# A change to a kernel

A Trainium2 kernel in raw Bass. Each change is traced through the code before it is run; then its result is given, and at the end why.

## The inputs

From the reference program:

~~~python
D_MODEL = 1024
BATCH = 1
SEQ = 512
DEPTH = 2
HEAD_DIM = 64
CHUNK = 64
MIX_HALF = D_MODEL // 2
N_EVEN = (DEPTH + 1) // 2
N_ODD = DEPTH // 2
NORM_EPS = 1e-6
RWKV_HEADS = MIX_HALF // HEAD_DIM
RWKV_DECAY_RANK = 64
RWKV_ICLR_RANK = 64
RWKV_GATE_RANK = 128
RWKV_IN = 3 * MIX_HALF + RWKV_DECAY_RANK + RWKV_ICLR_RANK + RWKV_GATE_RANK
RWKV_GN_EPS = 64e-5
RWKV_DECAY_SCALE = float(np.exp(-0.5))
GLA_HEADS = 4
GLA_DV = MIX_HALF // GLA_HEADS
GLA_DK = GLA_DV // 2
GLA_KEY = GLA_HEADS * GLA_DK
GLA_GATE_RANK = 16
GLA_GATE_NORM = 16.0
GLA_IN = 2 * GLA_KEY + MIX_HALF + GLA_GATE_RANK + MIX_HALF
HGRN_HEADS = 4
HGRN_DV = MIX_HALF // HGRN_HEADS
HGRN_DK = HGRN_DV // 2
HGRN_KEY = HGRN_HEADS * HGRN_DK
HGRN_IN = 2 * HGRN_KEY + 2 * MIX_HALF
SSD_HEADS = MIX_HALF // HEAD_DIM
SSD_GROUPS = 2
SSD_STATE = 64
SSD_CONV = 4
SSD_XBC = MIX_HALF + 2 * SSD_GROUPS * SSD_STATE
SSD_IN = MIX_HALF + SSD_XBC + SSD_HEADS
EVEN_IN = RWKV_IN + GLA_IN
ODD_IN = HGRN_IN + SSD_IN
~~~

The reference program's inputs, by name, type and shape:

~~~text
x: float32 [1, 512, 1024]
c: float32 [1, 1024]
norm_gain: float32 [2, 2, 1024]
w_ada: float32 [2, 1024, 6144]
b_ada: float32 [2, 6144]
w_in_even: float32 [1, 1024, 3344]
w_in_odd: float32 [1, 1024, 2824]
w_out: float32 [2, 1024, 1024]
a_mu: float32 [1, 1792]
a_w0: float32 [1, 512]
a_w_up: float32 [1, 64, 512]
a_a0: float32 [1, 512]
a_a_up: float32 [1, 64, 512]
a_g_up: float32 [1, 128, 512]
a_k_k: float32 [1, 512]
a_k_a: float32 [1, 512]
a_r_k: float32 [1, 8, 64]
a_ln_gain: float32 [1, 512]
a_ln_bias: float32 [1, 512]
b_alpha_up: float32 [1, 16, 256]
b_alpha_bias: float32 [1, 256]
b_norm_gain: float32 [1, 128]
c_lb: float32 [2, 256]
c_norm_gain: float32 [1, 128]
d_conv_w: float32 [1, 4, 768]
d_conv_b: float32 [1, 768]
d_dt_bias: float32 [1, 8]
d_a_log: float32 [1, 8]
d_skip: float32 [1, 8]
d_norm_gain: float32 [1, 512]
w_router: float32 [1024, 16]
router_bias: float32 [16]
w_gate: float32 [2, 16, 1024, 512]
w_up: float32 [2, 16, 1024, 512]
w_down: float32 [2, 16, 512, 1024]
final_gain: float32 [1024]
~~~

## The kernel

This version passes the check below. Parts that the changes do not touch are left out, as marked.

~~~python
from contextlib import ExitStack
import concourse.bass as bass
from concourse import mybir
F32 = mybir.dt.float32
I32 = mybir.dt.int32
ALU = mybir.AluOpType
ACT = mybir.ActivationFunctionType
AX_X = mybir.AxisListType.X
P = 128
D = 1024
T = 512
KD = D // P
NT = T // P
# ... lines 14 to 19 left out
E = 16
GRP = 4
FE = 512
MAX_BLOCKS = 24
BIG = 1e30
RING = 3
SLOT = 8 * 512
ROWS1 = [("a_mu", 14), ("a_w0", 4), ("a_a0", 4), ("a_k_k", 4), ("a_k_a", 4), ("a_r_k", 4), ("a_ln_gain", 4),
         ("a_ln_bias", 4), ("b_alpha_bias", 2), ("b_norm_gain", 1), ("c_lb", 4), ("c_norm_gain", 1),
         ("d_conv_w", 24), ("d_conv_b", 6), ("d_norm_gain", 4), ("final_gain", 8)]
ROWS2 = [("b_ada", 96), ("norm_gain", 32)]
# ... lines 31 to 47 left out
def zone(tensor, start, end):
    place = [start]
    def take(*shape):
        n = 1
        for size in shape:
            n *= size
        ap = tensor[:, place[0]:place[0] + n]
        place[0] += n
        assert place[0] <= end
        if len(shape) == 2:
            ap = ap.rearrange("p (a b) -> p a b", b=shape[1])
        if len(shape) == 3:
            ap = ap.rearrange("p (a b c) -> p a b c", b=shape[1], c=shape[2])
        return ap
    return take, place
def bc(ap, n, at):
    u = ap.unsqueeze(at)
    shape = list(u.shape)
    shape[at] = n
    return u.to_broadcast(shape)
def trunk(nc, A, out):
    h_dram = nc.dram_tensor("h_rows", [T, D], F32, kind="Internal").ap()
    y_dram = nc.dram_tensor("expert_rows", [MAX_BLOCKS * P, D], F32, kind="Internal").ap()
    COL = columns()
    PLAN = chunk_plan()
    with ExitStack() as ctx:
# ... lines 74 to 76 left out
        def sem(name):
            if name not in made:
                made[name] = ctx.enter_context(nc.semaphore(name))
            return made[name]
        PS = ctx.enter_context(nc.psum_tensor("banks", [P, 8, 512], F32))
# ... lines 82 to 86 left out
        y_ = sb("y_features", KD * T)
        y = y_[:, :].rearrange("p (k t) -> p k t", t=T)
        work = sb("work", 20992)
        KEEP = 7168
        cst, _ = zone(sb("constants", 128 * 19 + 1024), 0, 128 * 19 + 1024)
        ident = cst(P)
# ... lines 93 to 103 left out
        small, _ = zone(sb("small", 3608), 0, 3608)
# ... lines 105 to 122 left out
        lbt = small(12)
# ... lines 124 to 135 left out
        idx_tok = sb("idx_tok", MAX_BLOCKS + 2, I32)
# ... lines 137 to 146 left out
        def slot_w(kind, l, i):
            if kind == "in":
                return sum(w for _, w in IN_PIECES[l][i])
# ... lines 150 to 152 left out
        def arrived(eng, key):
            n = where[key]
            eng.wait_ge(slot_loaded[n % RING], 16 * sum(key is not None for key in PLAN[n % RING:n + 1:RING]))
# ... lines 156 to 167 left out
        ring2 = [work[:, 4096 * i:4096 * (i + 1)] for i in range(3)]
        mo, mo_at = zone(work, 3 * 4096, 20992)
        xg = mo(2, D)
        xTb = mo(8, P)
        sgt = mo(FE)
        actb = mo(FE)
        aT = mo(4, P)
        yb = mo(D)
        ro, _ = zone(work, mo_at[0], 20480)
        moe_w = []
        for j in range(2):
# ... lines 179 to 185 stand in the diff
        r2 = ro(NT, 8)
        gs = ro(NT, GRP)
        gm = ro(NT, GRP)
        m1 = ro(NT)
        idc = ro(NT, E)
        oh = ro(2, NT * E)
        both = ro(NT, E)
        gk = ro(2, NT)
        gsum = ro(NT)
        rank = ro(NT, E)
        cnt = ro(E)
        nov = ro(E)
        ove = ro(E)
        over = ro(E)
        qq = ro(NT, E)
        q0 = ro(NT, E)
        blk = ro(NT, E)
        rin = ro(NT, E)
# ... lines 204 to 206 left out
        ohb = ro(MAX_BLOCKS)
        ohr = ro(P)
        tabf = ro(32)
        la, la_at = zone(work, KEEP, 20992)
# ... lines 211 to 221 left out
        lrms = work[:, KEEP:KEEP + 4 * T].rearrange("p (a b) -> p a b", b=T)
        kz, _ = zone(work, 0, KEEP)
# ... lines 224 to 228 left out
        rz, rz_at = zone(work, KEEP, 20992)
# ... lines 230 to 234 left out
        uz, _ = zone(work, rz_at[0] - 2048, rz_at[0])
# ... lines 236 to 239 left out
        ez, _ = zone(ring, 0, 2 * SLOT)
        SGA, CS, EB, KK, KT, KA, BE, B1, ALP, RHO = [[take(m, P) for take in (ez, rz)]
                                                     for m in (8, 4, 4, 4, 4, 4, 4, 4, 8, 8)]
        SG = [ap[:, 0:4, :] for ap in SGA]
        AA = [ap[:, 4:8, :] for ap in SGA]
# ... lines 245 to 253 left out
        sz, _ = zone(work, 0, KEEP)
# ... lines 255 to 265 left out
        sw, _ = zone(work, KEEP, 20992)
# ... lines 267 to 280 left out
        def pairs_of(eng, l):
            return eng.value_load(table[0:1, 30 + l:31 + l], min_val=8, max_val=MAX_BLOCKS // 2)
        def further_pairs(eng, l):
            return eng.value_load(table[0:1, 26 + l:27 + l], min_val=7, max_val=MAX_BLOCKS // 2 - 1)
        PARTS = ("gate", "up", "down")
        w_loaded = [[sem(f"l{l}_{w}_{j}_loaded") for j in ("even", "odd") for w in PARTS]
                    for l in range(DEPTH)]
        gathered = [[sem(f"l{l}_{j}_rows_gathered") for j in ("even", "odd")] for l in range(DEPTH)]
# ... lines 289 to 308 left out
        def act_blocks(l, n):
            return sum(b[3] in WITH_ACT for b in BLOCKS[0][:NB[0] if l else n]) + \
                (sum(b[3] in WITH_ACT for b in BLOCKS[1][:n]) if l else 0)
        def chunk_blocks(l, i):
            return l * NB[0] + sum(b[0] <= i for b in BLOCKS[l])
# ... lines 314 to 323 left out
        half_place = [y_[:, 2048 * i:2048 * (i + 1)].rearrange("p (k n) -> p k n", n=256) for i in range(2)]
        half_acc = [acc.rearrange("p a b -> p (a b)")[:, 256 * i:256 * (i + 1)] for i in range(4)]
        block = ctx.enter_context(nc.Block())
# ... lines 327 to 335 stand in the diff
            def load(n):
                if PLAN[n] == ("out", 0, 1):
                    sp.wait_ge(sem("rwkv_done"), NT - 1)
                if n >= RING and PLAN[n - RING] is not None:
                    kind, l, i = PLAN[n - RING]
                    if kind == "ada":
                        sp.wait_ge(sem("ada_used"), 12 * l + i + 1)
                    elif kind == "in":
                        sp.wait_ge(sem("proj_done"), chunk_blocks(l, i))
                    else:
                        sp.wait_ge(sem("outproj_done"), 8 * l + 4 * (i + 1))
                kind, l, i = PLAN[n]
                dst, src = ring_ap(PLAN[n]), w_src(PLAN[n])
                if kind == "in" and len(IN_PIECES[l][i]) == 2:
                    (_, w), (c2, w2) = IN_PIECES[l][i]
                    sp.dma_start(dst[:, :, w:w + w2], A["w_in_even"][0].rearrange("(k p) n -> p k n", p=P)
                                 [:, :, c2:c2 + w2]).then_inc(sem("second_piece_loaded"), 16)
                    dst = dst[:, :, 0:w]
                sp.dma_start(dst, src).then_inc(slot_loaded[n % RING], 16)
            ws = [A["w_gate"], A["w_up"], A["w_down"]]
            n = 0
            for l in range(DEPTH):
# ... lines 358 to 367 left out
                sp.wait_ge(sem("outproj_done"), 8 * (l + 1))
                sp.wait_ge(sem("x_ready"), 9 * l + 1)
                for j in range(2):
                    for i in range(3):
                        sp.dma_start(moe_w[j][i], ws[i][l, j].rearrange("(k p) n -> p k n", p=P))\
                          .then_inc(w_loaded[l][3 * j + i], 16)
                sp.wait_ge(sem("table_ready"), l + 1)
                further = further_pairs(sp, l)
                with sp.Fori(0, further) as it:
                    for j in range(2):
                        e = sp.value_load(table[0:1, bass.ds(it * 2 + (j + 2), 1)], min_val=0, max_val=E - 1)
                        for i in range(3):
                            sp.wait_ge(sem(f"l{l}_{PARTS[i]}_done"), it * 2 + (j + 1))
                            src = ws[i][l][bass.ds(e, 1)].rearrange("o (k p) n -> p (o k) n", p=P)
                            sp.dma_start(moe_w[j][i], src).then_inc(w_loaded[l][3 * j + i], 16)
                sp.wait_ge(sem(f"l{l}_down_done"), further * 2 + 2)
                sp.sem_inc(sem("passed"), 1)
        @block.gpsimd
        def _(pool):
# ... lines 387 to 396 left out
            fill(ident, 0.0)
            keep_where(ident, 0, [[-1, P]], 1, ALU.not_equal, 1.0)
# ... lines 399 to 412 left out
            for hh in LV:
                for m, half, lo in ((lev_up.get(hh), 1, 0), (lev_lo.get(hh), 0, hh)):
# ... lines 415 to 417 left out
                    v = m.rearrange("p (n two h) -> p n two h", two=2, h=hh)[:, :, half, :]
# ... lines 419 to 425 left out
            for ap, n, mult in ((iota16, E, 0), (iota24, MAX_BLOCKS, 0), (iota128, P, 0), (pidx, 1, 1)):
                link(pool.iota(scratch_i[:, 0:n], pattern=[[1, n]], base=0, channel_multiplier=mult))
                link(pool.tensor_copy(ap, scratch_i[:, 0:n]))
# ... lines 429 to 435 stand in the diff
                if i >= 4:
                    pool.wait_ge(sem("half_summed"), i - 3)
# ... lines 438 to 442 left out
            for l in range(DEPTH):
# ... lines 444 to 458 left out
                with pool.Fori(0, further) as it:
                    for j in range(2):
                        gather(bass.ds(it * 2 + (j + 2), 1), j, it * 2 + (j + 1), it * 2 + (j + 3))
                gather(bass.ds(further * 2 + 2, 1), 0, further * 2 + 1, further * 2 + 3)
# ... lines 463 to 475 stand in the diff
            def link(ins):
                steps[0] += 1
                ins.then_inc(sem("act_order"), 1)
                act.wait_ge(sem("act_order"), steps[0])
            def sigmoid(ap, src):
                link(act.activation(ap, src, ACT.Exp, scale=-1.0))
                link(act.activation(ap, ap, ACT.Ln, bias=epsc[:, 3:4]))
                return act.activation(ap, ap, ACT.Exp, scale=-1.0)
            act.dma_start(work[0:KD, 4096 + 2 * P:4096 + 3 * P], A["c"][0].rearrange("(k p) -> k p", p=P)).then_inc(sem("c_loaded"), 16)
            act.dma_start(work[:, 0:4096].rearrange("p (a d) -> p a d", d=D),
# ... lines 486 to 491 left out
            for tile, rows in enumerate((ROWS1, ROWS2)):
                c = 0
                for name, k in rows:
                    act.dma_start(work[c:c + k, 4096 + tile * P:4096 + (tile + 1) * P],
                                 rows_of(name)).then_inc(sem("rows_loaded"), 16)
                    c += k
            act.wait_ge(sem("pool_const"), 1)
            act.wait_ge(sem("x_turned"), 1)
            sigmoid(cexp, PS[:, 5, 0:KD]).then_inc(sem("setup_exp"), 1)
# ... lines 501 to 504 left out
            act.dma_start(wr, A["w_router"].rearrange("(k p) e -> p k e", p=P)).then_inc(sem("params_loaded"), 16)
            act.dma_start(dtb, A["d_dt_bias"].to_broadcast([P, 8])).then_inc(sem("params_loaded"), 16)
# ... lines 507 to 520 stand in the diff
                    act.wait_ge(sem("x_ready" if n else "x_copied"), x_at(n, k))
                    act.activation(h[:, k, :], xT[:, k, :], ACT.Square).then_inc(sem("sq_ready"), 1)
                act.wait_ge(sem("ms_ready"), n + 1)
                link(act.activation(rs, PS[:, 6, :], ACT.Ln, bias=epsc[:, 0:1], scale=1.0 / D))
                act.activation(rs, rs, ACT.Exp, scale=-0.5).then_inc(sem("rstd_ready"), 1)
                if n < 4:
                    act.wait_ge(sem("amul_ready"), l + 1)
                for k in range(KD):
                    act.wait_ge(sem("xn_ready"), KD * n + k + 1)
                    if n < 4:
                        act.activation(h[:, k, :], h[:, k, :], ACT.Identity, scale=amul[:, l, place, k:k + 1],
                                       bias=mod[:, l, 24 * place + k:24 * place + k + 1]).then_inc(sem("h_ready"), 1)
                    else:
                        act.activation(h[:, k, :], h[:, k, :], ACT.Copy, scale=prm_col("final_gain", k))\
                           .then_inc(sem("h_ready"), 1)
            def projections(l):
                for n, (c, c0, w, kind, j) in enumerate(BLOCKS[l]):
# ... lines 538 to 548 left out
                    if l == 0 and n == 5:
                        act.wait_ge(sem("proj_copied"), 4)
                        link(act.activation(wad[0:64, :], wad[0:64, :], ACT.Tanh))
                        sigmoid(gdp, gdp).then_inc(sem("setup_exp"), 1)
                    if n in AFTER[l]:
                        attention(l, AFTER[l][n])
            def attention(l, step):
                level = step - LEVELS
                if step == LOGS and l == 0:
                    act.wait_ge(sem("log_pre"), 1)
                    link(act.activation(le, le, ACT.Exp))
# ... lines 560 to 563 left out
                elif step == SUMS or 0 <= level < lev_n - 1:
                    n = 0 if step == SUMS else level + 1
                    act.wait_ge(sem("lev_diff"), lev_n * l + n + 1)
                    act.activation(le, le, ACT.Exp).then_inc(sem("lev_exp"), 1)
                elif step == TILE_DECAYS:
                    act.wait_ge(sem("lev_ready"), (lev_n + 1) * (l + 1))
                    act.activation(le, lgf, ACT.Exp).then_inc(sem("tile_decay"), 1)
                    act.wait_ge(sem("end_keys"), 2 * l + 1)
                    act.activation(le, le, ACT.Exp).then_inc(sem("tile_decay"), 1)
                elif step == GATED:
# ... lines 574 to 576 left out
                    for hd in range(4):
# ... lines 578 to 580 left out
                        act.activation(lrms[:, hd, :], lrms[:, hd, :], ACT.Exp, scale=-0.5).then_inc(sem("o_rstd"), 1)
            def f2(ap):
                return ap.rearrange("p a b -> p (a b)")
            def front(t, piece):
                sga, sg, aa, cs, eb, b1 = (buffer[t % 2] for buffer in (SGA, SG, AA, CS, EB, B1))
                if piece == 0:
# ... lines 587 to 589 left out
                    for j in range(4):
                        act.activation(sg[:, j, :], PS[:, 6, j * P:(j + 1) * P], ACT.Exp, scale=-1.0,
                                       bias=negw0[:, j:j + 1])
                        ins = act.activation(aa[:, j, :], PS[:, 7, j * P:(j + 1) * P], ACT.Exp, scale=-1.0,
# ... lines 594 to 596 left out
                    act.activation(sga, sga, ACT.Exp, scale=-1.0).then_inc(sem("lora_exp"), 1)
                elif piece == 1:
# ... lines 599 to 602 left out
                    act.activation(eb, cs, ACT.Exp, scale=-RW)
                    link(act.activation(sg, sg, ACT.Exp, scale=-RW))
                    act.activation(cs, cs, ACT.Exp, scale=RW).then_inc(sem("decays_ready"), 1)
                elif piece == 2:
                    act.wait_ge(sem("kk_ss"), t + 1)
                    link(act.activation(f2(b1), PS[:, 7, :], ACT.Ln, bias=epsc[:, 2:3]))
                    act.activation(b1, b1, ACT.Exp, scale=-0.5).then_inc(sem("kk_rn"), 1)
            def turned(t):
                act.wait_ge(sem("turns"), t + 1)
                for i, dst in enumerate((Vt, kaT, beT)):
                    act.activation(dst, PS[:, i, :], ACT.Copy)
# ... lines 614 to 619 stand in the diff
                for t in range(NT):
                    for n in range(5):
# ... lines 622 to 632 left out
                    act.activation(f2(WnT), PS[:, 3, :], ACT.Copy).then_inc(sem("rw_copied"), 1)
# ... lines 634 to 636 left out
                    act.activation(f2(SG[t % 2]), PS[:, 6, :], ACT.Copy).then_inc(sem("ys_copied"), 1)
                    if t + 1 < NT:
                        turned(t + 1)
                    eb = EB[t % 2]
                    act.wait_ge(sem("gn_sum"), 2 * t + 2)
# ... lines 642 to 648 stand in the diff
                    act.wait_ge(sem("seg_diff"), t + 1)
                    act.activation(Es, Es, ACT.Exp).then_inc(sem("seg_exp"), 1)
                    act.activation(ec, PS[:, 2:4, :].rearrange("p a (b c) -> p (a b) c", c=P), ACT.Exp)
                    act.activation(dte, dte, ACT.Exp).then_inc(sem("seg_exp"), 1)
# ... lines 653 to 655 left out
                for g in range(2):
                    act.wait_ge(sem("o_ms"), 8 + g + 1)
                    dst = Es if g == 0 else MT
                    half = f2(dst)[:, 0:512]
                    link(act.activation(half, PS[:, g, :], ACT.Ln, bias=epsc[:, 0:1], scale=1.0 / 256))
                    act.activation(half, half, ACT.Exp, scale=-0.5).then_inc(sem("o_rstd"), 1)
            def experts(l):
                for t in range(NT):
                    act.wait_ge(sem("rows_turned"), NT * l + t + 1)
                    b = 2 * (t % 2)
                    act.activation(y_[:, t * D:(t + 1) * D], PS[:, b:b + 2, :].rearrange("p a b -> p (a b)"), ACT.Copy)\
# ... lines 667 to 669 left out
                act.dma_start(h_dram.rearrange("(a p) d -> p a d", p=P),
                              y_[:, :].rearrange("p (a d) -> p a d", d=D)).then_inc(row_dma, 16)
                act.wait_ge(sem("logits_ready"), l + 1)
                act.activation(sc, PS[:, 4, 0:NT * E].rearrange("p (a b) -> p a b", b=E), ACT.Exp, scale=-1.0)\
# ... lines 674 to 681 left out
                with act.Fori(0, pairs) as it:
                    for j in range(2):
                        b1 = it * 2 + (j + 1)
                        act.wait_ge(sem(f"l{l}_gate_done"), b1)
                        act.activation(sgt, PS[:, 0, :], ACT.Exp, scale=-1.0).then_inc(sem(f"l{l}_gate_exp"), 1)
                        x_copy(b1 + 1)
                        act.wait_ge(sem(f"l{l}_down_done"), b1)
                        act.wait_ge(row_dma, b1 * 16)
                        act.activation(yb, PS[:, 5:7, :].rearrange("p a b -> p (a b)"), ACT.Copy)\
                           .then_inc(sem(f"l{l}_y_copied"), 1)
# ... lines 692 to 697 stand in the diff
            experts(0)
            norm(2)
            projections(1)
            ssd()
            norm(3)
            experts(1)
            norm(4)
            for t in range(NT):
                act.wait_ge(sem("rows_turned"), NT * DEPTH + t + 1)
                b = 2 * (t % 2)
                act.activation(y_[:, t * D:(t + 1) * D], PS[:, b:b + 2, :].rearrange("p a b -> p (a b)"), ACT.Copy)\
                   .then_inc(sem("rows_copied"), 1)
                act.wait_ge(sem("rows_copied"), NT * DEPTH + t + 1)
                act.dma_start(out[0, t * P:(t + 1) * P, :], y_[:, t * D:(t + 1) * D]).then_inc(sem("out_stored"), 16)
            act.wait_ge(sem("out_stored"), 16 * NT)
        @block.tensor
        def _(pe):
            mm = nc.tensor.matmul
            tr = nc.tensor.transpose
            pe.wait_ge(sem("pool_const"), 1)
            pe.wait_ge(sem("c_loaded"), 16)
            tr(PS[:, 5, 0:KD], work[0:KD, 4096 + 2 * P:4096 + 3 * P], ident[0:KD, 0:KD]).then_inc(sem("x_turned"), 1)
            pe.wait_ge(sem("x_loaded"), 16)
            for k in range(KD):
                if k >= 4:
                    pe.wait_ge(sem("x_copied"), k - 3)
# ... lines 724 to 733 stand in the diff
                    ins = mm(PS[:, 7, 4 * i + j:4 * i + j + 1], lhsT=acc[:, i % 2, j * P:(j + 1) * P],
                             rhs=ones[:, 0:1], start=True, stop=True)
# ... lines 736 to 742 left out
            def norm(n):
                for k in range(KD):
                    pe.wait_ge(sem("sq_ready"), KD * n + k + 1)
                    ins = mm(PS[:, 6, :], lhsT=ones, rhs=h[:, k, :], start=(k == 0), stop=(k == KD - 1))
                ins.then_inc(sem("ms_ready"), 1)
            def projections(l):
                last = -1
                for n, (c, c0, w, kind, j) in enumerate(BLOCKS[l]):
# ... lines 751 to 763 left out
                    elif kind == "dt":
                        for t in range(NT):
                            for k in range(KD):
                                ins = mm(PS[:, b, 8 * t:8 * t + 8], lhsT=h[:, k, t * P:(t + 1) * P],
                                         rhs=W[:, k, c0:c0 + 8], start=(k == 0), stop=(k == KD - 1))
                    else:
                        for k in range(KD):
                            if n == 0:
                                pe.wait_ge(sem("h_ready"), KD * 2 * l + k + 1)
                            ins = mm(PS[0:w, b, :], lhsT=W[:, k, c0:c0 + w], rhs=h[:, k, :],
# ... lines 774 to 837 left out
            def f2(ap):
                return ap.rearrange("p a b -> p (a b)")
            def front(t, piece):
# ... lines 841 to 857 left out
                elif piece == 2:
                    pe.wait_ge(sem("kk_sq"), t + 1)
                    mm(PS[:, 7, :], lhsT=headones, rhs=f2(B1[t % 2]), start=True, stop=True).then_inc(sem("kk_ss"), 1)
# ... lines 861 to 865 left out
            def turns(t):
                pe.wait_ge(sem("st_done"), 2 * t + 1)
# ... lines 868 to 910 left out
            def solve(t):
# ... lines 912 to 925 left out
                for c in range(2):
                    po = 64 * c
                    pe.wait_ge(sem("st_done"), 2 * t + c + 1)
# ... lines 929 to 958 left out
            def rwkv():
                pe.wait_ge(sem("yhalf"), 1)
                pe.wait_ge(sem("setup_exp"), 3)
# ... lines 962 to 979 left out
            def ssd():
# ... lines 981 to 984 left out
                for t in range(NT):
                    ins = tr(PS[:, 4, t * P:(t + 1) * P], Bf[:, t * P:(t + 1) * P], ident)
# ... lines 987 to 991 left out
                for t in range(NT):
                    ts = slice(t * P, (t + 1) * P)
# ... lines 994 to 1019 left out
            def outproj(l):
                pe.wait_ge(sem("mix_done"), l + 1)
                for n in range(KD):
# ... lines 1023 to 1026 left out
                    W = ring_ap(("out", l, n // 4))
                    for k in range(KD):
                        ins = mm(PS[:, n % 4, :], lhsT=W[:, k, (n % 4) * P:(n % 4 + 1) * P], rhs=y[:, k, :],
# ... lines 1030 to 1038 stand in the diff
                for t in range(NT):
                    if t >= 2:
                        pe.wait_ge(sem("rows_copied"), NT * l + t - 1)
                    for k in range(KD):
                        ins = tr(PS[:, 2 * (t % 2) + k // 4, (k % 4) * P:(k % 4 + 1) * P], h[:, k, t * P:(t + 1) * P], ident)
                    ins.then_inc(sem("rows_turned"), 1)
                pe.wait_ge(sem("choices_ready"), l + 1)
                for t in range(NT):
                    for s in range(t + 1):
                        mm(PS[:, 5, t * E:(t + 1) * E], lhsT=(upper if s == t else ones), rhs=both[:, s, :],
                           start=(s == 0), stop=(s == t))
                for s in range(NT):
                    ins = mm(PS[:, 5, NT * E:(NT + 1) * E], lhsT=ones, rhs=both[:, s, :], start=(s == 0), stop=(s == NT - 1))
                ins.then_inc(sem("rank_ready"), 1)
                for n in range(2 * NT):
                    pe.wait_ge(sem("place_ready"), 2 * NT * l + n + 1)
                    mm(PS[:, 6, 0:MAX_BLOCKS], lhsT=ohr, rhs=ohb, start=(n == 0), stop=(n == 2 * NT - 1))\
# ... lines 1056 to 1058 left out
                def turn_x(j, loads):
                    pe.wait_ge(gathered[l][j], loads)
                    for k in range(KD):
                        ins = tr(PS[:, 2 + k // 4, (k % 4) * P:(k % 4 + 1) * P], xg[:, j, k * P:(k + 1) * P], ident)
                    ins.then_inc(sem(f"l{l}_xt_turned"), 1)
                turn_x(0, 16)
                with pe.Fori(0, pairs) as it:
                    for j in range(2):
                        b1 = it * 2 + (j + 1)
                        wg, wu, wd = moe_w[j]
                        pe.wait_ge(sem(f"l{l}_xt_copied"), b1)
                        pe.wait_ge(w_loaded[l][3 * j], (it + 1) * 16)
# ... lines 1071 to 1073 left out
                        pe.wait_ge(w_loaded[l][3 * j + 1], (it + 1) * 16)
                        for k in range(KD):
# ... lines 1076 to 1089 stand in the diff
                for t in range(NT):
                    pe.wait_ge(sem("combined"), NT * l + t + 1)
                    if t >= 2:
# ... lines 1093 to 1105 stand in the diff
            outproj(0)
            norm(1)
            experts(0)
            norm(2)
# ... lines 1110 to 1112 left out
            norm(3)
            experts(1)
            norm(4)
            pe.wait_ge(sem("h_ready"), KD * 5)
            for t in range(NT):
                if t >= 2:
                    pe.wait_ge(sem("rows_copied"), NT * DEPTH + t - 1)
                for k in range(KD):
                    ins = tr(PS[:, 2 * (t % 2) + k // 4, (k % 4) * P:(k % 4 + 1) * P], h[:, k, t * P:(t + 1) * P], ident)
                ins.then_inc(sem("rows_turned"), 1)
        @block.vector
        def _(dve):
# ... lines 1125 to 1127 left out
            def signal(ins, name):
                steps[name] = steps.get(name, 0) + 1
                ins.then_inc(sem(name), 1)
                dve.wait_ge(sem(name), steps[name])
            def tt(out, a, b, op):
                return dve.tensor_tensor(out, a, b, op)
# ... lines 1134 to 1137 left out
            def f2(ap):
                return ap.rearrange("p a b -> p (a b)")
# ... lines 1140 to 1146 stand in the diff
                arrived(dve, ("ada", 0, i))
                if i >= 2:
# ... lines 1149 to 1155 left out
            def parameters():
                dve.wait_ge(sem("x_turned"), KD + 2)
                n1 = sum(n for _, n in ROWS1)
                link(dve.tensor_copy(prm[:, 0, 0:n1], PS[:, 4, 0:n1]))
                link(dve.tensor_copy(prm[:, 1, :], PS[:, 4, P:2 * P]))
                dve.wait_ge(sem("params_loaded"), 16 * 9)
                for par in range(2):
                    pp = slice(64 * par, 64 * par + 64)
# ... lines 1164 to 1180 left out
            def norm(n):
                dve.wait_ge(sem("rstd_ready"), n + 1)
                for k in range(KD):
                    tt(h[:, k, :], xT[:, k, :], rs, ALU.mult).then_inc(sem("xn_ready"), 1)
            def projections(l):
                for n, (c, c0, w, kind, j) in enumerate(BLOCKS[l]):
# ... lines 1187 to 1299 left out
            def tile_decays(l):
# ... lines 1301 to 1310 left out
                signal(tt(f2(lkp), f2(lk), le, ALU.mult), "end_keys")
            def state(l, t):
                dve.wait_ge(sem("ls_ps"), 3 * l + t + 1)
                if t == 0:
                    link(dve.tensor_copy(f2(lq)[:, 512:768], PS[:, 6, 256:512]))
# ... lines 1316 to 1337 left out
            def front(t, piece):
                ts = slice(t * P, (t + 1) * P)
                r_t, k_t, v_t = rr[:, :, ts], kk_[:, :, ts], vv[:, :, ts]
                sg, aa, cs, eb, kk, kt, ka, be, b1, alp, rho = (
                    buffer[t % 2] for buffer in (SG, AA, CS, EB, KK, KT, KA, BE, B1, ALP, RHO))
                if piece == 0:
                    link(tt(kk, k_t, col("a_k_k"), ALU.mult))
                    signal(tt(b1, kk, kk, ALU.mult), "kk_sq")
                elif piece == 1:
                    dve.wait_ge(sem("lora_exp"), t + 1)
                    link(dve.tensor_tensor_scan(f2(cs), reset64, f2(sg), 0.0, ALU.mult, ALU.add))
                    signal(tt(sg, cs, sg, ALU.subtract), "cs_ready")
                    link(stt(kt, aa, -1.0, col("a_k_a"), ALU.add, ALU.mult))
                    link(stt(kt, kt, 1.0, k_t, ALU.add, ALU.mult))
                elif piece == 2:
# ... lines 1353 to 1358 stand in the diff
                elif piece == 3:
                    dve.wait_ge(sem("kk_rn"), t + 1)
                    link(tt(kk, kk, b1, ALU.mult))
                    link(stt(sg, kk, -1.0, sg, ALU.mult, ALU.mult))
                    for par in range(2):
                        pp = slice(64 * par, 64 * par + 64)
                        link(dve.tensor_copy(alp[pp, par::2, :], sg[pp]))
                    link(tt(be, be, kk, ALU.mult))
                elif piece == 4:
                    link(tt(b1, r_t, kt, ALU.mult))
                    signal(tt(b1, b1, col("a_r_k"), ALU.mult), "feat_ready")
                elif piece == 5:
                    dve.wait_ge(sem("bonus_sum"), t + 1)
                    signal(tt(b1, PS[:, 7, :].rearrange("p (a b) -> p a b", b=P), v_t, ALU.mult), "bonus_used")
            def score_copy(t, n):
# ... lines 1374 to 1377 left out
                signal(tt(dst, ps, bc(mask, 8, 1), ALU.mult), "score_copied")
            def inversion(t):
                for dst, src, mask in ((Tm, X, lev_lo[1]), (TT, XT, lev_up[1])):
                    link(dve.tensor_copy(dst, bc(ident, 8, 1)))
                    link(dve.copy_predicated(dst, bc(mask, 8, 1).bitcast(I32), src))
                signal(dve.tensor_copy(Tm[:, 0:1, 0:1], Tm[:, 0:1, 0:1]), "inv_ready")
                for n in range(5):
                    for o in range(2):
# ... lines 1386 to 1390 left out
                        signal(dve.copy_predicated(dst, bc(mask[LV[n + 1]], 8, 1).bitcast(I32), ps), "inv_ready")
                    if t + 1 < NT:
                        front(t + 1, n)
            def states(t):
                for c in range(2):
# ... lines 1396 to 1400 left out
                    for par in range(2):
                        pp = slice(64 * par, 64 * par + 64)
# ... lines 1403 to 1408 left out
            def head_norm(t, n):
                ts = slice(t * P, (t + 1) * P)
                sg, cs, eb, b1 = (buffer[t % 2] for buffer in (SG, CS, EB, B1))
# ... lines 1412 to 1447 left out
            def lower_bounds():
                c0, c1 = prm_col("c_lb", 0, 2), prm_col("c_lb", 2, 2)
# ... lines 1450 to 1452 left out
            def lower_bounds_end():
                e0, e1 = lbt[:, 4:6], lbt[:, 6:8]
                dve.wait_ge(sem("setup_exp"), 2)
                link(tt(lbt[:, 0:2], e0, e1, ALU.add))
                link(dve.reciprocal(lbt[:, 0:2], lbt[:, 0:2]))
                link(tt(e0, e0, lbt[:, 0:2], ALU.mult))
                link(tt(e1, e1, lbt[:, 0:2], ALU.mult))
                link(tt(lbt[:, 0:2], e0, e1, ALU.add))
                link(tt(lb, lbt[:, 0:2], e0, ALU.subtract))
                link(tsc(omlb, lb, -1.0, ALU.mult, 1.0, ALU.add))
            def ssd():
                signal(stt(f2(dz), f2(dt), -1.0, f2(dt), ALU.mult, ALU.min), "setup_step")
                dve.wait_ge(sem("setup_exp"), 4)
# ... lines 1466 to 1537 left out
            def choose(l):
# ... lines 1539 to 1588 left out
                link(stt(blk, qq, 15.0, bc(over, NT, 1), ALU.add, ALU.add))
                link(tt(blk, blk, q0, ALU.mult))
                link(tt(blk, blk, bc(iota16, NT, 1), ALU.add))
# ... lines 1592 to 1597 left out
                link(dve.tensor_copy(idx_dest[:, :], f2(destf)))
                link(dve.tensor_copy(tabf[:, 0:E], iota16))
                w3 = rank.rearrange("p a b -> p (a b)")
                for b in range(8):
                    link(tsc(idc[:, 0, :], ove, float(b), ALU.is_le))
                    link(dve.tensor_reduce(tabf[:, E + b:E + b + 1], idc[:, 0, :], AX_X, ALU.add))
                link(tsc(tabf[:, E:E + 8], tabf[:, E:E + 8], float(E - 1), ALU.min))
                link(tsc(tabf[:, 24:25], ove[:, E - 1:E], 0.0, ALU.is_gt, 8.0, ALU.add))
                for m in (2.0, 4.0, 6.0):
                    link(tsc(tabf[:, 25:26], ove[:, E - 1:E], m, ALU.is_gt))
# ... lines 1608 to 1619 left out
                signal(dve.tensor_copy(idx_tok[:, 0:MAX_BLOCKS], PS[:, 6, 0:MAX_BLOCKS]), "table_ready")
            def experts(l):
# ... lines 1622 to 1624 left out
                with dve.Fori(0, pairs) as it:
                    for j in range(2):
                        b1 = it * 2 + (j + 1)
                        dve.wait_ge(sem(f"l{l}_gate_exp"), b1)
                        tsc(sgt, sgt, 1.0, ALU.add).then_inc(so, 1)
                        dve.wait_ge(so, it * 6 + (3 * j + 1))
                        dve.reciprocal(sgt, sgt).then_inc(so, 1)
                        dve.wait_ge(so, it * 6 + (3 * j + 2))
# ... lines 1633 to 1645 stand in the diff
                    for k in range(KD):
                        xs = xT[:, k, t * P:(t + 1) * P]
# ... lines 1648 to 1651 left out
                    signal(ins, "comb_added")
                signal(dve.tensor_copy(lsum[:, 0:1], lsum[:, 1:2]), "x_ready")
# ... lines 1654 to 1670 stand in the diff
            experts(0)
            link(dve.memset(f2(Cp), 0.0))
            norm(2)
# ... lines 1674 to 1676 left out
            norm(3)
            experts(1)
            norm(4)
# ... lines 1680 to 1683 left out
def kernel(**inputs):
# ... lines 1685 to 1693 left out
    out = nc.dram_tensor("out_0_dram", (1, T, D), F32, kind="ExternalOutput").ap()
# ... lines 1695 to 1697 left out
~~~

## The check

Each version is built for the chip and then run in the instruction-level simulator with its race detector on. The run must end, and the outputs must be finite and agree with the reference within bounds. A version can fail by a data race, a semaphore race, a deadlock, NaN or inf, wrong values, a read of memory that it has not written, or a refusal by the build. The simulator fills memory that was never written with NaN and refuses most reads of bytes that still belong to an earlier tile.

## Change 1, to the kernel above

~~~diff
--- before.py
+++ after.py
@@ -179,7 +179,7 @@
             base = [ring[:, s * SLOT:s * SLOT + 4096] for s in range(3)] if j == 0 else ring2
             moe_w.append((base[0].rearrange("p (k n) -> p k n", n=512), base[1].rearrange("p (k n) -> p k n", n=512),
                           base[2].rearrange("p (k n) -> p k n", n=1024)))
-        cg = zone(work, 0, 3 * 4096)[0](4, D)
+        cg = zone(work, 0, 3 * 4096)[0](2 * NT, D)
         sc = ro(NT, E)
         sel = ro(NT, E)
         r1 = ro(NT, 8)
@@ -327,9 +327,7 @@
         @block.sync
         def _(sp):
             def load_half(i):
-                if i < 2:
-                    sp.wait_ge(sem("rows_cleared"), 16)
-                else:
+                if i >= 2:
                     sp.wait_ge(sem("half_used"), i - 1)
                 sp.dma_start(half_place[i % 2], A["w_ada"][1].rearrange("(k p) n -> p k n", p=P)
                              [:, :, 256 * i:256 * (i + 1)]).then_inc(sem(f"half_loaded{i % 2}"), 16)
@@ -429,7 +427,7 @@
             link(pool.iota(scratch_i[:, 0:NT], pattern=[[P, NT]], base=0, channel_multiplier=1))
             link(pool.tensor_copy(tokid, scratch_i[:, 0:NT]))
             pool.memset(idx_tok[:, :], 0).then_inc(sem("pool_const"), 1)
-            pool.wait_ge(sem("setup_step"), 2)
+            pool.wait_ge(sem("setup_step"), 1)
             pool.wait_ge(sem("ada_summed"), 12)
             for i in range(HALVES):
                 pool.wait_ge(sem(f"half_loaded{i % 2}"), 16 * (i // 2 + 1))
@@ -463,13 +461,11 @@
                 pool.wait_ge(sem(f"l{l}_rows_stored"), (further * 2 + 3) * 16)
                 pool.sem_inc(sem("passed"), 1)
                 for t in range(NT):
-                    if t >= 2:
-                        pool.wait_ge(sem("comb_turned"), NT * l + t - 1)
                     for k in range(2):
                         pool.indirect_dma_start(
-                            cg[:, (t % 2) * 2 + k, :], None, y_dram,
+                            cg[:, t * 2 + k, :], None, y_dram,
                             bass.IndirectOffsetOnAxis(ap=idx_dest[:, k * NT + t:k * NT + t + 1], axis=0))\
-                            .then_inc(sem(f"expert_rows{t % 2}"), 16)
+                            .then_inc(sem(f"expert_rows{t}"), 16)
         @block.scalar
         def _(act):
             steps = [0]
@@ -507,14 +503,9 @@
             act.dma_start(alog, A["d_a_log"].to_broadcast([P, 8])).then_inc(sem("params_loaded"), 16)
             act.dma_start(rbias, A["router_bias"].unsqueeze(0).to_broadcast([P, E])).then_inc(sem("params_loaded"), 16)
             act.dma_start(rs_skip, A["d_skip"].to_broadcast([P, 8])).then_inc(sem("params_loaded"), 16)
-            act.wait_ge(sem("setup_step"), 1)
-            act.dma_start(y_dram[E * P:, :].rearrange("(b p) d -> p b d", p=P), bc(y_[:, 0:D], MAX_BLOCKS - E, 1))\
-               .then_inc(sem("rows_cleared"), 16)
             for k in range(KD):
                 act.wait_ge(sem("x_turned"), k + 2)
                 act.activation(xT[:, k, :], PS[:, k % 4, :], ACT.Copy).then_inc(sem("x_copied"), 1)
-            act.wait_ge(sem("setup_step"), 3)
-            act.activation(lbt[:, 4:8], lbt[:, 4:8], ACT.Exp).then_inc(sem("setup_exp"), 1)
             def norm(n):
                 l, place = n // 2, n % 2
                 for k in range(KD):
@@ -614,6 +605,9 @@
                 act.activation(alT, PS[:, 4, :], ACT.Copy).then_inc(sem("turned"), 1)
             def rwkv():
                 act.wait_ge(sem("half_used"), HALVES)
+                act.wait_ge(sem("st_done"), 1)
+                act.dma_start(y_dram[E * P:, :].rearrange("(b p) d -> p b d", p=P), bc(f2(RHO[1]), MAX_BLOCKS - E, 1))\
+                   .then_inc(sem("rows_cleared"), 16)
                 for piece in range(3):
                     front(0, piece)
                 turned(0)
@@ -642,7 +636,7 @@
                     link(act.activation(f2(eb), PS[:, 7, :], ACT.Ln, bias=epsc[:, 1:2], scale=1.0 / 64))
                     act.activation(eb, eb, ACT.Exp, scale=-0.5).then_inc(sem("gn_rstd"), 1)
             def ssd():
-                act.wait_ge(sem("setup_step"), 4)
+                act.wait_ge(sem("setup_step"), 3)
                 act.activation(dz, dz, ACT.Exp)
                 act.activation(alog, alog, ACT.Exp).then_inc(sem("setup_exp"), 1)
                 for t in range(NT):
@@ -692,6 +686,8 @@
                         act.wait_ge(sem(f"l{l}_y_copied"), b1)
                         act.dma_start(y_dram[bass.ds((it * 2 + j) * P, P), :], yb).then_inc(row_dma, 16)
             norm(0)
+            act.wait_ge(sem("setup_step"), 2)
+            act.activation(lbt[:, 4:8], lbt[:, 4:8], ACT.Exp).then_inc(sem("setup_exp"), 1)
             projections(0)
             rwkv()
             norm(1)
@@ -724,10 +720,6 @@
                 for t in range(NT):
                     ins = tr(PS[:, k % 4, t * P:(t + 1) * P], work[:, t * D + k * P:t * D + (k + 1) * P], ident)
                 ins.then_inc(sem("x_turned"), 1)
-            pe.wait_ge(sem("rows_loaded"), 16 * (len(ROWS1) + len(ROWS2)))
-            n1 = sum(n for _, n in ROWS1)
-            tr(PS[:, 4, 0:n1], work[0:n1, 4096:4096 + P], ident[0:n1, 0:n1])
-            tr(PS[:, 4, P:2 * P], work[:, 4096 + P:4096 + 2 * P], ident).then_inc(sem("x_turned"), 1)
             def ada_sums(i):
                 pe.wait_ge(sem("ada_used"), i + 1)
                 for j in range(4):
@@ -1030,9 +1022,10 @@
                                  start=(k == 0), stop=(k == KD - 1))
                     ins.then_inc(sem("outproj_done"), 1)
             def experts(l):
-                pe.wait_ge(sem("h_ready"), KD * (2 * l + 2))
                 for t in range(NT):
                     for k in range(KD):
+                        if t == 0:
+                            pe.wait_ge(sem("h_ready"), KD * (2 * l + 1) + k + 1)
                         ins = mm(PS[:, 4, t * E:(t + 1) * E], lhsT=h[:, k, t * P:(t + 1) * P], rhs=wr[:, k, :],
                                  start=(k == 0), stop=(k == KD - 1))
                 ins.then_inc(sem("logits_ready"), 1)
@@ -1076,14 +1069,16 @@
                             ins = mm(PS[:, 1, :], lhsT=xTb[:, k, :], rhs=wu[:, k, :], start=(k == 0), stop=(k == KD - 1))
                         ins.then_inc(sem(f"l{l}_up_done"), 1)
                         turn_x(1 - j, (it + 1) * 16 if j == 0 else (it + 2) * 16)
-                        pe.wait_ge(sem(f"l{l}_act_done"), b1)
-                        for k in range(4):
-                            ins = tr(PS[:, 4, k * P:(k + 1) * P], actb[:, k * P:(k + 1) * P], ident)
-                        ins.then_inc(sem(f"l{l}_at_turned"), 1)
-                        pe.wait_ge(sem(f"l{l}_at_copied"), b1)
+                        for s in range(2):
+                            pe.wait_ge(sem(f"l{l}_act_done"), it * 4 + (2 * j + s + 1))
+                            for k in (2 * s, 2 * s + 1):
+                                ins = tr(PS[:, 4, k * P:(k + 1) * P], actb[:, k * P:(k + 1) * P], ident)
+                            ins.then_inc(sem(f"l{l}_at_turned"), 1)
                         pe.wait_ge(w_loaded[l][3 * j + 2], (it + 1) * 16)
                         for n in range(2):
                             for k in range(4):
+                                if n == 0 and k % 2 == 0:
+                                    pe.wait_ge(sem(f"l{l}_at_copied"), it * 4 + (2 * j + k // 2 + 1))
                                 ins = mm(PS[:, 5 + n, :], lhsT=aT[:, k, :], rhs=wd[:, k, n * 512:(n + 1) * 512],
                                          start=(k == 0), stop=(k == 3))
                         ins.then_inc(sem(f"l{l}_down_done"), 1)
@@ -1093,13 +1088,18 @@
                         pe.wait_ge(sem("comb_added"), NT * l + t - 1)
                     for k in range(KD):
                         ins = tr(PS[:, 2 * (t % 2) + k // 4, (k % 4) * P:(k % 4 + 1) * P],
-                                 cg[:, (t % 2) * 2, k * P:(k + 1) * P], ident)
+                                 cg[:, 2 * t, k * P:(k + 1) * P], ident)
                     ins.then_inc(sem("comb_turned"), 1)
             pe.wait_ge(sem("pool_const"), 2)
             pe.wait_ge(sem("params_loaded"), 16 * 9)
             for i in range(12):
+                if i == 4:
+                    norm(0)
                 if i == 8:
-                    norm(0)
+                    pe.wait_ge(sem("rows_loaded"), 16 * (len(ROWS1) + len(ROWS2)))
+                    n1 = sum(n for _, n in ROWS1)
+                    tr(PS[:, 4, 0:n1], work[0:n1, 4096:4096 + P], ident[0:n1, 0:n1])
+                    tr(PS[:, 4, P:2 * P], work[:, 4096 + P:4096 + 2 * P], ident).then_inc(sem("x_turned"), 1)
                 ada_sums(i)
             projections(0)
             rwkv()
@@ -1140,7 +1140,6 @@
             def sigmoid_tail(ap):
                 link(tsc(ap, ap, 1.0, ALU.add))
                 link(dve.reciprocal(ap, ap))
-            signal(dve.memset(y_[:, 0:D], 0.0), "setup_step")
             dve.wait_ge(sem("setup_exp"), 1)
             signal(tt(cond, cexp, PS[:, 5, 0:KD], ALU.mult), "setup_step")
             def ada_chunk(i):
@@ -1353,6 +1352,8 @@
                     dve.wait_ge(sem("decays_ready"), t + 1)
                     link(tt(ka, kt, cs, ALU.mult))
                     link(tt(be, aa, cs, ALU.mult))
+                    if t == 1:
+                        dve.wait_ge(sem("rows_cleared"), 16)
                     for par in range(2):
                         pp = slice(64 * par, 64 * par + 64)
                         link(tt(rho[pp, par::2, :], r_t[pp], eb[pp], ALU.mult))
@@ -1633,13 +1634,18 @@
                         tt(sgt, sgt, PS[:, 0, :], ALU.mult).then_inc(so, 1)
                         dve.wait_ge(so, it * 6 + (3 * j + 3))
                         dve.wait_ge(sem(f"l{l}_up_done"), b1)
-                        tt(actb, sgt, PS[:, 1, :], ALU.mult).then_inc(sem(f"l{l}_act_done"), 1)
-                        dve.wait_ge(sem(f"l{l}_at_turned"), b1)
-                        dve.tensor_copy(aT, PS[:, 4, :].rearrange("p (a b) -> p a b", b=P))\
-                           .then_inc(sem(f"l{l}_at_copied"), 1)
+                        for s in range(2):
+                            half = slice(s * 256, s * 256 + 256)
+                            tt(actb[:, half], sgt[:, half], PS[:, 1, half], ALU.mult)\
+                                .then_inc(sem(f"l{l}_act_done"), 1)
+                        for s in range(2):
+                            dve.wait_ge(sem(f"l{l}_at_turned"), it * 4 + (2 * j + s + 1))
+                            dve.tensor_copy(aT[:, 2 * s:2 * s + 2, :],
+                                            PS[:, 4, s * 256:s * 256 + 256].rearrange("p (a b) -> p a b", b=P))\
+                               .then_inc(sem(f"l{l}_at_copied"), 1)
                 for t in range(NT):
-                    dve.wait_ge(sem(f"expert_rows{t % 2}"), 32 * (2 * l + t // 2 + 1))
-                    c0, c1 = cg[:, (t % 2) * 2, :], cg[:, (t % 2) * 2 + 1, :]
+                    dve.wait_ge(sem(f"expert_rows{t}"), 32 * (l + 1))
+                    c0, c1 = cg[:, 2 * t, :], cg[:, 2 * t + 1, :]
                     link(tsc(c0, c0, gk[:, 0, t:t + 1], ALU.mult))
                     signal(stt(c0, c1, gk[:, 1, t:t + 1], c0, ALU.mult, ALU.add), "combined")
                     dve.wait_ge(sem("comb_turned"), NT * l + t + 1)
@@ -1654,17 +1660,16 @@
             link(dve.memset(lsum, 0.0))
             for i in range(12):
                 ada_chunk(i)
-                if i == 6:
+                if i == 5:
+                    norm(0)
+                if i == 9:
                     parameters()
                     lower_bounds()
-                if i == 8:
-                    lower_bounds_end()
-                if i == 9:
-                    norm(0)
             dve.wait_ge(sem("pool_const"), 2)
             modulation(0)
             projections(0)
             modulation(1)
+            lower_bounds_end()
             rwkv()
             outproj(0)
             norm(1)
~~~

### Trace

1. Hunks in the diff's order.
   - `cg` grows from (4, D) to (8, D) of `work`.
   - `load_half` drops the `rows_cleared` wait.
   - Pool waits `setup_step` 1, not 2.
   - Pool gathers into eight `cg` rows on four semaphores `expert_rows{t}`, with no `comb_turned` wait.
   - Act drops the early clearing DMA and the early `lbt` Exp. Clearing moves into `rwkv` with source `RHO[1]`. The `ssd` wait becomes 3. The Exp follows `norm(0)`.
   - PE moves the row transposes (bank 4) to i == 8 and `norm(0)` to i == 4. `experts` waits `h_ready` per k. The `actb` transposes and `aT` waits split into halves. `comb` transposes read `cg[:, 2 * t]`.
   - DVE drops the `y_` memset, adds a `rows_cleared` wait at t == 1, splits the `actb` and `aT` writes, and reads `cg` by 2t. `norm(0)` goes to i == 5, `parameters` and `lower_bounds` to i == 9, and `lower_bounds_end` after `modulation(1)`.

2. Space of `cg`: 8 * 1024 = 8192 elements, against the zone end 12288. It overlays `ring2[0]` and `ring2[1]`, the j = 1 gate and up weights. Could a gather overwrite weights in use? Pool first waits `rows_stored` for `(further * 2 + 3) * 16`. Row stores follow `y_copied`, which follows `down_done`, so every gate, up and down matmul has finished. This closes.

3. Gather counts: each t has two DMAs of 16 per layer. DVE waits 32 at l = 0 and 64 at l = 1, both full totals, so the rule in the Trainium skill's "DMA: Bandwidth & Descriptors" that only the full count means landed data is met. Slots for t = 0..3 are 0-1, 2-3, 4-5, 6-7, so the lost `comb_turned` wait protected nothing that is still reused. DVE waits `comb_turned` for each t before leaving the layer, so PE's reads are over before `work` is reused.

4. Semaphore `setup_step`: the old signals were memset 1, `cond` 2, lower bounds 3, ssd 4. They are now `cond` 1, lower bounds 2, ssd 3. Pool waits 1, act 2, act ssd 3, which fit. The lower-bounds signal itself is in an omitted line, but the old wait of 3 fixes its count. `setup_exp` keeps its order: cexp 1, lbt 2, gdp 3, ssd 4.

5. Can the setup order deadlock? Act copies `xT` up to `x_turned` 9; PE supplies 1 + 8 = 9 before the loop. Act squares, and PE `norm(0)` at i == 4 gives `ms_ready`. Act gives `rstd_ready`, and DVE `norm(0)` at i == 5 goes on. Act then waits `amul_ready` 1, which DVE gives in modulation after chunk 11, needing no `lbt` Exp. DVE at i == 9 waits `x_turned` 10; PE raises it after `ada_sums(7)`, needing from DVE only `ada_used` 8. DVE's `setup_exp` 2 wait comes after projections, and act runs the Exp before its own. No cycle appears.

6. Bank 4 after `parameters`: DVE copies it after chunk 9. PE `ada_sums(10)` waits `ada_used` 11, issued by DVE afterwards, so later PE writes to bank 4 are ordered. The row data at `work[:, 4096:4352]` are read later by PE. Projections, whose `h_ready` depends on all chunks, come after that read.

7. Clearing source: `f2(RHO[1])` is 8 * 128 = 1024 elements, the same shape as `y_[:, 0:D]`. `rho` is written only for `par::2` halves, so its remainder must be zeroed beforehand. Is the memset before the first `st_done`, and does that `st_done` come before DVE needs act's `front(0)`? The DVE `rwkv` body is omitted and cannot be settled. The printed reuse is guarded: DVE's first real write to `RHO[1]` is t == 1, after the new `rows_cleared` wait. The DVE wait also precedes all expert stores to `y_dram`. `y_` has no earlier writer than the half loads, so the dropped wait loses nothing.

8. `h_ready` in PE experts: for l = 0 the values are 9..16, for l = 1 25..32. Norms 1 and 3 produce exactly those. For t = 1..3 everything is already ready. The bank 0-3 transposes come after k = 7.

9. Split counts: `act_done` waits `it * 4 + (2 * j + s + 1)`. It gives 1, 2 for block 1; 3, 4 for block 2; 5, 6 for block 3. With further = 11, the last block (it = 11, j = 1) gives 47, 48. DVE adds two per block. `at_turned` and `at_copied` use the same numbers, and the matmul at n == 0 waits at k = 0 and k = 2. Counts agree.

10. Who touches bank 4 in block 1? DVE runs `tt(actb[:, half], ...)` for s = 0 and s = 1, raising `act_done` to 1 then 2. PE at `act_done` 1 transposes k = 0, 1 into `PS[:, 4, 0:256]` and raises `at_turned` to 1. At `act_done` 2 it transposes k = 2, 3 into `PS[:, 4, 256:512]`. DVE, after the second `tt`, waits only `at_turned` 1 and copies `PS[:, 4, 0:256]`. Does anything keep PE's second pair apart from that copy? PE waits `act_done` 2, already raised before the copy. `at_copied` is waited only after both transposes are issued. DVE does not wait for `at_turned` 2 until its second copy.

11. So the PE write of columns 256:512 and the DVE read of columns 0:256 are unordered, in the same bank and all four quadrants. Bytes differ, but the Trainium skill's "PSUM — Partial Sum Buffer" says that two engines in one bank and quadrant collide even at disjoint columns. The old code waited one `at_turned` after all four transposes and had no such overlap. Timing favours collision: the first pair of transposes likely finishes during DVE's second `tt`, after which both engines start together. It recurs in every block.

12. Next-block reuse of bank 4: PE's first transpose waits `act_done` 3, issued by DVE after both copies, so that edge is sound. The `actb` rewrite is also after `at_turned` 2.

13. Weighing: counts, gathers and setup order hold. The zero source rests on omitted lines. The printed fault is the unordered bank 4 pair in the expert loop. The forecast is a PSUM bank conflict, with some doubt whether disjoint columns are flagged.

Verdict before the run: it fails with a data race (chance of passing: 24 in 100).

### Result

The version failed with a data race.

~~~text
PsumBankConflict: PSUM bank conflict (core 0): DVE READ(banks) and the earlier PE WRITE(banks) both use PSUM bank 4, partitions 0-31, and nothing orders them: the earlier instruction is PE instruction #2009 and engine DVE is only synchronized with PE instructions through #2007.
Prior Instruction I-4179 :  PE Matmult out=[dt.float32@banks_set+2432:[[4096, 128], [1, 128]]] in=[dt.float32@constants_set:[[3456, 128], [1, 128]], dt.float32@work_set+16256:[[20992, 128], [1, 128]]] start_tensor_calc=True stop_tensor_calc=True is_transpose=True tile_size=(128, 128) tile_position=(0, 0)  update:S[l0_at_turned]++1
Current Instruction I-6770 : DVE TensorCopy wait:S[l0_at_turned]>=R[DVE_tmp_6767] out=[dt.float32@work_set+16384:[[20992, 128], [1, 256]]] in=[dt.float32@banks_set+2048:[[4096, 128], [1, 256]]]  update:S[l0_at_copied]++1
~~~

## Trying a fix

Steps 10 and 11 found this fault. PE instruction #2009 is the last transpose of the second pair, in bank 4; the DVE copy's `at_turned` wait covers PE only through #2007. A repair must put both pairs before the first copy, which needs no bank that left-out lines may use.

~~~diff
--- before.py
+++ after.py
@@ -1640,5 +1640,5 @@
                                 .then_inc(sem(f"l{l}_act_done"), 1)
                         for s in range(2):
-                            dve.wait_ge(sem(f"l{l}_at_turned"), it * 4 + (2 * j + s + 1))
+                            dve.wait_ge(sem(f"l{l}_at_turned"), it * 4 + (2 * j + 2))
                             dve.tensor_copy(aT[:, 2 * s:2 * s + 2, :],
                                             PS[:, 4, s * 256:s * 256 + 256].rearrange("p (a b) -> p a b", b=P))\
~~~

Both copies now wait for 2 in block 1 and 4 in block 2, so neither meets a PE write to bank 4. PE's second pair needs only `act_done` 2, raised before the DVE wait, so no cycle forms. PE's next bank 4 write waits for the following `act_done`, after both copies. The halves of `actb` and `aT` stay split. A later fault in the eight-row gathers could still show, but their counts and space fit. Chance of passing: 91 in 100.

The patched version passed the check.

The run confirms that awaiting both transpose pairs removes the bank 4 conflict, and the check reports no second fault; no chip run of the patched version is shown. The patch cures the fault, since sharing a bank requires some order between the second pair and the first copy. It gives up the overlap of DVE's first copy with PE's second pair and makes the second copy's wait redundant. The word "must" before the try was too strong: a PE wait for the first `at_copied` before its second pair would order the two accesses the other way round. That order was not run.

## Why change 1 failed

The deciding rule comes from the message and agrees with the Trainium skill's "PSUM — Partial Sum Buffer": two engines in one bank and quadrant conflict even at disjoint columns. The passing kernel transposed all four blocks before one `at_turned`, which DVE awaited before its single copy.

By that page, a chip is exposed too: an overlap in time raises `PSUM_COLLISION` (status 1004) and readers can get wrong data. No chip run is shown.

The trace in hindsight. The forecast before the run was right, by the real cause. Steps 10 and 11 decided it, and they hold.

The result settles step 13's doubt "whether disjoint columns are flagged": they are. Step 11's remark that timing favours collision was a guess, which the message does not measure. Step 4's lower-bounds signal and step 7's zeroing of `RHO[1]` rested on left-out lines. The patched version keeps both arrangements and passed, which supports them in the simulator only.

To carry over. When one handoff through a PSUM bank is split into halves, check whether the producer may write the second half while another engine reads the first. Separate columns do not separate accesses to the same bank and quadrant.
